# A change to a kernel

A Trainium2 kernel in raw Bass. Each change is traced through the code before it is run; then its result is given, and at the end why.

## The inputs

From the reference program:

~~~python
D_MODEL = 1024
BATCH = 1
SEQ = 256
DEPTH = 1
N_MEM = 256
ML_HEADS = 4
ML_DQK = 128
ML_DV = 256
ML_CHUNK = 64
ML_CONV = 4
FX_HEADS = 8
FX_DH = 128
FX_BLOCK = 128
CA_HEADS = 4
CA_DH = 256
N_EXPERTS = 32
TOP_K = 4
D_FF = D_MODEL
SWIGLU_LIMIT = 7.0
SWIGLU_ALPHA = 1.702
EPS = 1e-5
N_BRANCH = 3
ML_QK_W = ML_HEADS * ML_DQK
ML_V_W = ML_HEADS * ML_DV
FX_W = FX_HEADS * FX_DH
CA_W = CA_HEADS * CA_DH
BRANCH_W = 1024
SPLITS = (ML_QK_W, ML_QK_W, ML_V_W, ML_HEADS, ML_HEADS, ML_V_W,
          FX_W, FX_W, FX_W, FX_HEADS, CA_W, N_BRANCH * D_MODEL)
D_IN_PROJ = 2 * ML_QK_W + 2 * ML_V_W + 2 * ML_HEADS + 3 * FX_W + FX_HEADS + CA_W + N_BRANCH * D_MODEL
kernel_name = "hybrid_mlstm_fox_memxattn_moe"
_drawn_inputs = setup_inputs
def setup_inputs(seed: int = 0) -> dict:
    key = jax.random.key(seed)
    ks = jax.random.split(key, 24)
    f32 = jnp.float32
    nrm = lambda k, shape, s: jax.random.normal(k, shape, f32) * s
    Ld = DEPTH
    return {
        "x": nrm(ks[0], (BATCH, SEQ, D_MODEL), 1.0),
        "mem": nrm(ks[1], (BATCH, N_MEM, D_MODEL), 1.0),
        "norm_mix": 1.0 + nrm(ks[2], (Ld, D_MODEL), 0.1),
        "w_in": nrm(ks[3], (Ld, D_MODEL, D_IN_PROJ), D_MODEL ** -0.5),
        "b_ml_gates": jnp.concatenate([nrm(ks[4], (Ld, ML_HEADS), 0.1),
                                       3.0 + nrm(ks[5], (Ld, ML_HEADS), 0.5)], axis=-1),
        "conv_ml": nrm(ks[6], (Ld, ML_CONV, 2 * ML_QK_W), ML_CONV ** -0.5),
        "ml_head_norm": 1.0 + nrm(ks[7], (Ld, ML_V_W), 0.1),
        "b_fx_gate": 1.0 + nrm(ks[8], (Ld, FX_HEADS), 0.5),
        "norm_mem": 1.0 + nrm(ks[9], (Ld, D_MODEL), 0.1),
        "w_mem_kv": nrm(ks[10], (Ld, D_MODEL, 2 * CA_W), D_MODEL ** -0.5),
        "w_branch": nrm(ks[11], (Ld, N_BRANCH, BRANCH_W, D_MODEL), BRANCH_W ** -0.5),
        "w_out": nrm(ks[12], (Ld, D_MODEL, D_MODEL), D_MODEL ** -0.5),
        "norm_moe": 1.0 + nrm(ks[13], (Ld, D_MODEL), 0.1),
        "w_router": nrm(ks[14], (Ld, D_MODEL, N_EXPERTS), D_MODEL ** -0.5),
        "b_router": nrm(ks[15], (Ld, N_EXPERTS), 0.01),
        "w_exp_in": nrm(ks[16], (Ld, N_EXPERTS, D_MODEL, 2 * D_FF), D_MODEL ** -0.5),
        "b_exp_in": nrm(ks[17], (Ld, N_EXPERTS, 2 * D_FF), 0.01),
        "w_exp_out": nrm(ks[18], (Ld, N_EXPERTS, D_FF, D_MODEL), D_FF ** -0.5),
        "b_exp_out": nrm(ks[19], (Ld, N_EXPERTS, D_MODEL), 0.01),
        "norm_final": 1.0 + nrm(ks[20], (D_MODEL,), 0.1),
    }
def setup_inputs(seed=0):
    import zlib
    import numpy as np
    out = dict(_drawn_inputs(seed))
    spreads = {}
    factors = {'b_exp_in': 8.0, 'b_exp_out': 8.0}
    for name, (base, spread) in spreads.items():
        noise = np.random.default_rng([zlib.crc32(name.encode()), seed]).standard_normal(out[name].shape)
        drawn = base * np.exp(spread * noise) if base else spread * noise
        out[name] = __import__('jax').numpy.asarray(drawn.astype(out[name].dtype))
    for name, factor in factors.items():
        out[name] = (out[name] * factor).astype(out[name].dtype)
    return out
~~~

## The kernel

This version passes the check below. Parts that the changes do not touch are left out, as marked.

~~~python
import concourse.bass as bass
from concourse import mybir
from contextlib import ExitStack
F32 = mybir.dt.float32
F32R = mybir.dt.float32r
I32 = mybir.dt.int32
U32 = mybir.dt.uint32
ALU = mybir.AluOpType
ACT = mybir.ActivationFunctionType
AX = mybir.AxisListType
P = 128
D = 1024
KT = D // P
S = 256
TT = S // P
ML_H, ML_DV = 4, 256
FX_H, CA_H = 8, 4
NE, TOPK, FF = 32, 4, 1024
EPS = 1e-5
LIMIT, ALPHA = 7.0, 1.702
FX_SCALE = float(128) ** -0.5
ML_SCALE = float(128) ** -0.5
CA_SCALE = float(256) ** -0.5
UW = 512
HW = UW // 2
RING = 3
W1, W2 = 2 * FF // UW, D // UW
AHEAD = 9
CAP = 64
PUT_BANKS = (7, 4, 5, 2)
ROUNDS = S // CAP
C_QK, C_V, C_I, C_F, C_O = 0, 1024, 2048, 2052, 2056
C_FQ, C_FK, C_FV, C_FF, C_CQ, C_G = 3080, 4104, 5128, 6152, 6160, 7184
SEGMENTS = [("mlqk", "T"), ("mlv", "N"), ("mlo", "N"), ("fxq", "T"), ("fxk", "T"), ("fxv", "N"),
            ("mk", "T"), ("mv", "N"), ("caq", "T"), ("g0", "T"), ("b0", "T"), ("g1", "T"),
            ("b1", "T"), ("g2", "T"), ("b2", "T"), ("out", "N")]
UNITS = [(name, kind, j) for name, kind in SEGMENTS for j in range(2)]
SLOTS = [(name, kind, j, half) for name, kind, j in UNITS for half in range(2)]
ON_DVE = {"b0", "b1", "b2", "out"}
FIRST = {name: 4 * i for i, (name, _) in enumerate(SEGMENTS)}
LAST_B2 = FIRST["b2"] + 3
STAGES = {}
def _stage(slot, *work):
    STAGES.setdefault(slot, []).append(work)
for _i in range(4):
    _stage((0, 2, 4, 6)[_i], "conv", _i)
    _stage((1, 3, 5, 7)[_i], "conv_silu", _i)
_stage(1, "gate_tokens")
_stage(3, "gates")
_stage(4, "gate_logs")
_stage(5, "gate_sums")
_stage(7, "gate_columns")
_stage(18, "mem_turn")
for _h in range(ML_H):
    _stage(11 + _h, "ml_scores", _h)
    _stage(12 + _h, "ml_values", _h)
_stage(16, "ml_norm")
_stage(17, "ml_scale")
_stage(34, "ml_turn")
_stage(45, "split_fx")
_stage(53, "split_ca")
for _q in range(3):
    _stage(61 + _q, "turn_out", _q)
for _h in range(FX_H):
    _stage(24 + _h, "fx_scores", _h)
    _stage(25 + _h, "fx_turn", _h)
    _stage(26 + _h, "fx_values", _h)
for _h in range(CA_H):
    _stage(36 + _h, "ca_scores", _h)
    _stage(37 + _h, "ca_turn", _h)
    _stage(38 + _h, "ca_values", _h)
BANK_USERS = {
    4: [("x", 0), ("gtok", 0), ("gates", 0)] + [("ml_s", h) for h in range(4)] + [("mem", 0)]
       + [("fx_s", h) for h in range(8)] + [("ml_y", 0)] + [("ca_s", h) for h in range(4)]
       + [("moe", 0), ("moe", 3)],
    5: [("x", 1), ("gcol", 0)] + [("ml_m", h) for h in range(4)] + [("mem", 1)]
       + [("fx_p", h) for h in range(8)] + [("ml_y", 1)] + [("ca_p", h) for h in range(4)]
       + [("moe", 1)],
    6: [("x", 2)] + [("ml_n0", h) for h in range(4)] + [("mem", 2)]
       + [("fx_o", h) for h in range(8)] + [("ml_y", 2)] + [("ca_o", h) for h in range(4)]
       + [("moe", 2)],
    7: [("rows", 0), ("x", 3)] + [("ml_n1", h) for h in range(4)] + [("mem", 3), ("ml_y", 3)],
}
OUT_BANKS = (4, 5, 6, 4)
def turn(bank, user):
    return BANK_USERS[bank].index(user) + 1
def act_drains(i):
    return sum(SLOTS[n][0] not in ON_DVE for n in range(i + 1))
def dve_drains(i):
    return sum(SLOTS[n][0] in ON_DVE for n in range(i + 1))
def build(nc, x, mem, norm_mix, w_in, b_ml_gates, conv_ml, ml_head_norm, b_fx_gate, norm_mem,
          w_mem_kv, w_branch, w_out, norm_moe, w_router, b_router, w_exp_in, b_exp_in,
          w_exp_out, b_exp_out, norm_final, out):
    ctx = ExitStack()
    with ctx:
        def sb(name, shape, dt=F32):
            return ctx.enter_context(nc.sbuf_tensor(name, shape, dt))
        def sem(name):
            return ctx.enter_context(nc.semaphore(name))
        bank = [ctx.enter_context(nc.psum_tensor(f"bank{b}", [P, 512], F32)) for b in range(8)]
        xs = sb("xs", [P, TT, D])
        fxqT = sb("fxqT", [P, KT, S])
        yfxT = fxqT
        big_c = sb("big_c", [P, KT * (S + 3)])
        pre = big_c[:, :].rearrange("p (c s) -> p c s", c=KT)
        tn = big_c[:, 0:2 * D].rearrange("p (t d) -> p t d", t=TT)
        big_a = sb("big_a", [P, 2 * (D + 4)])
        xn = big_a[:, 0:2 * D].rearrange("p (t d) -> p t d", t=TT)
        num = big_a[:, :].rearrange("p (t h v) -> p t h v", t=TT, h=ML_H)
        gsig = big_a[:, 0:2 * D].rearrange("p (c s) -> p c s", c=KT)
        merged = sb("merged", [P, KT, S])
        qkT, kmT = merged, merged
        b1rows = merged[:, :, :].rearrange("p c s -> p (c s)")
        gfin = sb("gfin", [P, D])
        ident = sb("ident", [P, P])
        before = sb("before", [P, P])
        ones = sb("ones", [P, P])
        slots_f = sb("slots_f", [P, CAP * ROUNDS + CAP])
        eps = sb("eps", [P, 1])
        warm_dump = sb("warm_dump", [P, 4])
        rows = sb("rows", [64, P])
        cols = sb("cols", [P, 64])
        g_mix, g_mem, g_moe, g_head = (cols[:, 8 * i:8 * i + 8] for i in range(4))
        conv_c = cols[:, 32:64].rearrange("p (j c) -> p j c", j=4)
        wg = sb("wg", [P, KT, 16])
        gtok = sb("gtok", [P, TT, 16])
        bF = sb("bF", [12, 1])
        bI = sb("bI", [4, 1])
        wr = sb("wr", [P, KT, NE])
        br = sb("br", [P, NE])
        ss = sb("ss", [P, 2, 4])
        sq = sb("sq", [P, 2])
        std = sb("std", [P, 2, 4])
        rstd = sb("rstd", [P, 2, 4])
        mrun = sb("mrun", [4, S])
        acol = sb("acol", [P, TT, 4])
        floor = sb("floor", [P, TT, 4])
        p_a = sb("p_a", [P, 512])
        p_bt = sb("p_bt", [P, 1024])
        p_b, p_t = p_bt[:, 0:512], p_bt[:, 512:1024]
        b2rows = p_bt
        negmax = sb("negmax", [P, 2])
        esum = sb("esum", [P, 2])
        rsum = sb("rsum", [P, 2])
        den = sb("den", [P, TT, 4])
        rden = sb("rden", [P, TT, 4])
        fac = sb("fac", [P, TT, 4])
        msq = sb("msq", [P, TT, 4])
        tT = fxqT
        moe_a = fxqT[:, :, :].rearrange("p c s -> p (c s)")
        moe_b = big_a
        got = moe_a[:, 0:512]
        gotT = moe_a[:, 512:1024].rearrange("p (q h c) -> p q h c", q=4, h=2)
        aT = moe_a[:, 1024:1536].rearrange("p (q h c) -> p q h c", q=4, h=2)
        selWT = moe_a[:, 1536:1792].rearrange("p (t n) -> p t n", t=TT)
        gate, lin, sig, act_out = (moe_b[:, 512 * n:512 * (n + 1)] for n in range(4))
        weighted = [moe_a[:, 0:D], moe_a[:, D:2 * D]]
        yS = p_a[:, :]
        pick_e = sb("pick_e", [P, CAP])
        sel = sb("sel", [P, TT, CAP])
        selW = sb("selW", [P, TT, 2, CAP])
        logits = sb("logits", [P, TT, NE])
        top = sb("top", [P, TT, 8])
        topi = sb("topi", [P, TT, 8], U32)
        topf = sb("topf", [P, TT, 8])
        topw = sb("topw", [P, TT, TOPK])
        hot = p_a[:, 0:256].rearrange("p (t j e) -> p t j e", t=TT, j=TOPK)
        mask = sb("mask", [P, TT, NE])
        comb = sb("comb", [P, TT, NE + 2])
        rank = sb("rank", [P, TT, NE + 2])
        most = sb("most", [P, 1], I32)
        mixing = ExitStack()
        def part(name, shape, dt=F32):
            return mixing.enter_context(nc.sbuf_tensor(name, shape, dt))
        ring = [part(f"ring{b}", [P, KT, UW]) for b in range(RING)]
        fxkT = part("fxkT", [P, KT, S])
        square_dump = [fxkT[:, 4 * t:4 * t + 4, :].rearrange("p c s -> p (c s)") for t in range(TT)]
        fxv = part("fxv", [P, TT, D])
        mems = fxv
        big_b = part("big_b", [P, 2 * D])
        caqT = big_b[:, :].rearrange("p (c s) -> p c s", c=KT)
        fpre, fabs, fexp, fln, lf, grow, arow_, mrow_ = (big_b[0:12, S * n:S * (n + 1)] for n in range(8))
        ipre = grow[0:4, :]
        arow = arow_[0:4, :]
        mrow = mrow_[0:4, :]
        big_e = part("big_e", [P, TT * ML_H * (ML_DV + 1)])
        mval = big_e[:, :].rearrange("p (t h v) -> p t h v", t=TT, h=ML_H)
        vm = big_e[:, 0:2 * D].rearrange("p (t d) -> p t d", t=TT)
        pick = part("pick", [12, 12, P])
        fxmask = part("fxmask", [P, 384])
        cF = part("cF", [12, S])
        big_f = part("big_f", [P, 2 * D])
        sig_o = big_f[:, :].rearrange("p (t d) -> p t d", t=TT)
        ycaT = big_f[:, :].rearrange("p (c s) -> p c s", c=KT)
        o_hi, o_lo = (part(f"o_{n}", [P, KT, S], F32R) for n in ("hi", "lo"))
        h_hi, h_lo = (part(f"h_{n}", [P, KT, S], F32R) for n in ("hi", "lo"))
        w_hi = [part(f"w_hi{n}", [P, KT, HW], F32R) for n in range(2)]
        w_lo = [part(f"w_lo{n}", [P, KT, HW], F32R) for n in range(2)]
        mixing.close()
        place = [sb(f"place{b}", [P, KT // 2, 2 * UW]) for b in range(2 * W1 + W2)]
        w1_buf = [place[0:W1], place[W1 + W2:2 * W1 + W2]]
        w2_buf = place[W1:W1 + W2]
        weights_in = [sem(f"weights_in{b}") for b in range(RING)]
        first_half_in = sem("first_half_in")
        weights_rounded, weights_split = sem("weights_rounded"), sem("weights_split")
        w1_in = [[sem(f"w1_in{p}{j}") for j in range(W1)] for p in range(2)]
        w1_used = [[sem(f"w1_used{p}{j}") for j in range(W1)] for p in range(2)]
        w2_in = [sem(f"w2_in{j}") for j in range(W2)]
        w2_used = [sem(f"w2_used{j}") for j in range(W2)]
        o_rounded, o_split = sem("o_rounded"), sem("o_split")
        turned_rounded = sem("turned_rounded")
        scaled_act = sem("scaled_act")
        x_in = [sem(f"x_in{t}") for t in range(TT)]
        mem_in, rows_in, gatew_in, gateb_in = (sem(n) for n in ("mem_in", "rows_in", "gatew_in", "gateb_in"))
        router_in, b1_in, b2_in, final_in, out_sent = (sem(n) for n in ("router_in", "b1_in", "b2_in", "final_in", "out_sent"))
        consts = sem("consts")
        pool_step = sem("pool_step")
        proj_done = sem("proj_done")
        act_drained, dve_drained = sem("act_drained"), sem("dve_drained")
        filled = {b: sem(f"bank{b}_filled") for b in range(4, 8)}
        drained = {b: sem(f"bank{b}_drained") for b in range(4, 8)}
        squares = sem("squares")
        std_ready = sem("std_ready")
        scaled = sem("scaled")
        ml_ready = sem("ml_ready")
        pre_zero = sem("pre_zero")
        conv_sum, conv_sig, qk_ready = sem("conv_sum"), sem("conv_sig"), sem("qk_ready")
        gate_lin, gate_log, gates_ready = sem("gate_lin"), sem("gate_log"), sem("gates_ready")
        act_step = sem("act_step")
        col_ready = sem("col_ready")
        ml_arg, ml_exp, ml_masked = sem("ml_arg"), sem("ml_exp"), sem("ml_masked")
        ml_num, ml_ms, ml_std, ml_y = sem("ml_num"), sem("ml_ms"), sem("ml_std"), sem("ml_y")
        max_ready, exp_ready, prob_ready, pt_ready, y_ready = (sem(n) for n in ("max_ready", "exp_ready", "prob_ready", "pt_ready", "y_ready"))
        dve_step = sem("dve_step")
        tT_ready, logits_done, topm_ready, topw_exp = (sem(n) for n in ("tT_ready", "logits_done", "topm_ready", "topw_exp"))
        mask_ready, rank_done, route_ready = (sem(n) for n in ("mask_ready", "rank_done", "route_ready"))
        sel_ready, selW_ready, gather_done, got_ready = (sem(n) for n in ("sel_ready", "selW_ready", "gather_done", "got_ready"))
        got_turned, gotT_ready, pick_ready, act_turned, act_ready = (sem(n) for n in ("got_turned", "gotT_ready", "pick_ready", "act_turned", "act_ready"))
        sq_ready, rstd_ready = sem("sq_ready"), sem("rstd_ready")
        b1_zero, b2_zero, round_end = sem("b1_zero"), sem("b2_zero"), sem("round_end")
        selT_done, selWT_ready = sem("selT_done"), sem("selWT_ready")
        gate_ready, sig_ready, ffn_step, aT_ready = (sem(n) for n in ("gate_ready", "sig_ready", "ffn_step", "aT_ready"))
        yS_ready, put_done, put_added = (sem(n) for n in ("yS_ready", "put_done", "put_added"))
        moe_end, final_std, final_sq = (sem(n) for n in ("moe_end", "final_std", "final_sq"))
        final_scaled, final_rstd = sem("final_scaled"), sem("final_rstd")
        final_ready = [sem(f"final_ready{t}") for t in range(TT)]
        block = ctx.enter_context(nc.Block())
        def unit_source(name, j):
            base = {"mlqk": C_QK, "mlv": C_V, "mlo": C_O, "fxq": C_FQ, "fxk": C_FK, "fxv": C_FV,
                    "caq": C_CQ, "g0": C_G, "g1": C_G + D, "g2": C_G + 2 * D}
            if name in base:
                m, c = w_in[0], base[name]
            elif name in ("mk", "mv"):
                m, c = w_mem_kv[0], D * (name == "mv")
            elif name == "out":
                m, c = w_out[0], 0
            else:
                m, c = w_branch[0, int(name[1])], 0
            return m[:, c + UW * j:c + UW * (j + 1)].rearrange("(k p) n -> p k n", p=P)
        def for_rounds(eng, body):
            eng.wait_ge(route_ready, 1)
            busiest = eng.value_load(most[0:1, 0:1], min_val=0, max_val=S)
            body(0)
            with eng.If(busiest > CAP):
                with eng.Fori(1, ROUNDS) as r:
                    with eng.If(busiest > r * CAP):
                        body(r)
        @block.sync
        def _(sp):
# ... lines 270 to 274 left out
            def load_w1(e, p, j):
                w = w_exp_in[0, e:e + 1] if isinstance(e, int) else w_exp_in[0, bass.ds(e, 1)]
                part_, low = j // 2, D // 2 * (j % 2)
                src = w[:, low:low + D // 2, FF * part_:FF * (part_ + 1)].rearrange("e (k p) n -> p (e k) n", p=P)
                sp.dma_start(w1_buf[p][j][:, :, :], src).then_inc(w1_in[p][j], 16)
            def load_w2(e, j):
                w = w_exp_out[0, e:e + 1] if isinstance(e, int) else w_exp_out[0, bass.ds(e, 1)]
                src = w[:, FF // 2 * j:FF // 2 * (j + 1), :].rearrange("e (k p) n -> p (e k) n", p=P)
                sp.dma_start(w2_buf[j][:, :, :], src).then_inc(w2_in[j], 16)
            for u, (name, kind, j) in enumerate(UNITS):
                b = u % RING
                if u == 21:
                    sp.wait_ge(proj_done, FIRST["caq"] + 3)
                    load_w1(0, 0, RING)
                if u == 25:
                    sp.wait_ge(proj_done, FIRST["caq"] + 11)
                    load_w2(0, 0)
                if u == 30:
# ... lines 293 to 312 left out
            def load_w1_after(pair, e, p):
                for j in range(W1):
                    sp.wait_ge(w1_used[p][j], pair)
                    load_w1(e, p, j)
            def load_w2_after(n, e):
                for j in range(W2):
                    sp.wait_ge(w2_used[j], n)
                    load_w2(e, j)
            def load_pair(pair, e):
                for p in range(2):
                    load_w1_after(pair, e + p, p)
                    load_w2_after(pair * 2 + p, e + p)
            sp.wait_ge(proj_done, FIRST["b2"] + 4)
            load_w1(1, 1, 0)
            for u in range(len(UNITS) - RING, len(UNITS)):
# ... lines 328 to 351 left out
        def _(pool):
# ... lines 353 to 371 left out
            for h in range(ML_H):
                pool.wait_ge(ml_exp, h + 1)
                for n, c in enumerate((0, 256)):
                    pool.affine_select(out=p_b[:, c:c + P], in_=p_b[:, c:c + P], compare_op=ALU.is_ge,
                                       fill=0.0, base=0, pattern=[[1, P]],
                                       channel_multiplier=-1).then_inc(ml_masked, 1)
            pool.wait_ge(proj_done, FIRST["g1"] + 1)
            pool.memset(b2rows[:, :], 0.0).then_inc(b2_zero, 1)
            pool.wait_ge(o_split, 6)
            pool.memset(b1rows, 0.0).then_inc(b1_zero, 1)
        ALL_CONSTS = 9
        @block.scalar
        def _(act):
            act.dma_start(rows[0:8, :], norm_mix[0].rearrange("(r n) -> r n", n=P)).then_inc(rows_in, 16)
            act.dma_start(rows[8:16, :], norm_mem[0].rearrange("(r n) -> r n", n=P)).then_inc(rows_in, 16)
            warmed = [0]
            def warm(fun):
                act.activation(warm_dump[:, warmed[0]:warmed[0] + 1], eps[:, :], fun)
                warmed[0] += 1
            def square_sums(src, n, loaded):
                for t in range(TT):
                    act.wait_ge(loaded[t], 16)
                    act.activation(square_dump[t], src[:, t, :], ACT.Square, accum_out=ss[:, t, 0:1]).then_inc(squares, 1)
                act.wait_ge(squares, 2 * n + 2)
                act.activation(std[:, :, 0:1], ss[:, :, 0:1], ACT.Sqrt, bias=eps[:, 0:1],
                               scale=1.0 / D).then_inc(std_ready, 1)
            def round_turned(hi, user, g):
                for q in range(4):
                    act.wait_ge(filled[4 + q], turn(4 + q, (user, q)))
                    for c in range(2):
                        ins = act.activation(hi[:, 2 * q + c, :], bank[4 + q][:, S * c:S * (c + 1)], ACT.Copy,
                                             scale=g[:, 2 * q + c:2 * q + c + 1])
                    ins.then_inc(turned_rounded, 1)
# ... lines 405 to 416 left out
            act.wait_ge(consts, 1)
            warm(ACT.Sqrt)
            square_sums(xs, 0, x_in)
            round_weights(0)
# ... lines 421 to 425 left out
            def drain(i):
                name, kind, j, half = SLOTS[i]
                if name in ON_DVE:
                    return
                act.wait_ge(proj_done, i + 1)
                src = pair = bank[i % 4][:, :].rearrange("p (c s) -> p c s", c=2)
                c0, col = 4 * j + 2 * half, UW * j + HW * half
                fun, scale = ACT.Copy, 1.0
                if name == "mlqk":
                    dst, src = pre[:, c0:c0 + 2, 3:S + 3], pair
                elif name == "mlv":
                    dst = mval[:, :, 2 * j + half, 0:ML_DV]
                elif name == "mlo":
                    dst, fun = sig_o[:, :, col:col + HW], ACT.Sigmoid
                elif name == "fxq":
                    dst, src, scale = fxqT[:, c0:c0 + 2, :], pair, FX_SCALE
                elif name == "fxk":
                    dst, src = fxkT[:, c0:c0 + 2, :], pair
                elif name == "fxv":
                    dst = fxv[:, :, col:col + HW]
                elif name == "mk":
                    dst, src = kmT[:, c0:c0 + 2, :], pair
                elif name == "mv":
                    dst = vm[:, :, col:col + HW]
                elif name == "caq":
                    dst, src = caqT[:, c0:c0 + 2, :], pair
                else:
                    if name in ("g1", "g2"):
                        act.wait_ge(dve_drained, 4 * int(name[1]))
                    dst, src, fun = gsig[:, c0:c0 + 2, :], pair, ACT.Sigmoid
                act.activation(dst, src, fun, scale=scale).then_inc(act_drained, 1)
            def conv_silu(i):
                act.wait_ge(conv_sum, 8 * (i + 1))
                act.activation(p_b[:, :], p_a[:, :], ACT.Sigmoid).then_inc(conv_sig, 1)
            def gate_logs():
                act.wait_ge(gate_lin, 1)
                act.activation(fabs, fpre, ACT.Abs).then_inc(act_step, 1)
                act.wait_ge(act_step, 1)
                act.activation(fexp, fabs, ACT.Exp, scale=-1.0).then_inc(act_step, 1)
                act.wait_ge(act_step, 2)
                act.activation(fln, fexp, ACT.Ln, bias=1.0).then_inc(gate_log, 1)
            def gate_columns():
                act.wait_ge(filled[5], turn(5, ("gcol", 0)))
                col = bank[5][:, 0:16].rearrange("p (w t h) -> p w t h", w=2, t=TT)
                act.activation(acol[:, :, :], col[:, 0], ACT.Copy)
                act.activation(floor[:, :, :], col[:, 1], ACT.Exp, scale=-1.0).then_inc(drained[5], 1)
            def ml_scores(h):
                act.wait_ge(ml_arg, h + 1)
                act.wait_ge(drained[5], turn(5, ("ml_m", h)))
                if h:
                    act.wait_ge(drained[4], turn(4, ("ml_s", h - 1)))
                act.activation(p_b[:, 0:384], p_a[:, 0:384], ACT.Exp).then_inc(ml_exp, 1)
            def ml_values(h):
                for t in range(TT):
                    act.wait_ge(filled[6 + t], turn(6 + t, (f"ml_n{t}", h)))
                    act.activation(p_scr[ML_H * t + h], bank[6 + t][:, 0:ML_DV], ACT.Square,
                                   accum_out=ss[:, t, h:h + 1]).then_inc(ml_num, 1)
                    act.activation(num[:, t, h, :], bank[6 + t][:, 0:ML_DV + 1],
                                   ACT.Copy).then_inc(drained[6 + t], 1)
            p_scr = [big_b[:, ML_DV * (4 * t + h):ML_DV * (4 * t + h + 1)] for t in range(TT) for h in range(ML_H)]
            def ml_norm():
                act.wait_ge(ml_ms, 1)
                act.activation(std[:, :, :], msq[:, :, :], ACT.Sqrt, bias=eps[:, 0:1],
                               scale=1.0 / ML_DV).then_inc(ml_std, 1)
            def fx_scores(h):
                act.wait_ge(max_ready, h + 1)
                if h:
                    act.wait_ge(filled[5], turn(5, ("fx_p", h - 1)))
                act.activation(p_b[:, 0:128], p_a[:, 0:128], ACT.Exp, bias=negmax[:, 0:1],
                               accum_out=esum[:, 0:1]).then_inc(exp_ready, 1)
                act.activation(p_b[:, 128:384], p_a[:, 128:384], ACT.Exp, bias=negmax[:, 1:2],
                               accum_out=esum[:, 1:2]).then_inc(exp_ready, 1)
            def fx_turn(h):
                act.wait_ge(filled[5], turn(5, ("fx_p", h)))
                if h:
                    act.wait_ge(filled[6], turn(6, ("fx_o", h - 1)))
                act.activation(p_t[:, 0:384], bank[5][:, 0:384], ACT.Copy).then_inc(drained[5], 1)
            def fx_values(h):
                act.wait_ge(filled[6], turn(6, ("fx_o", h)))
                act.activation(yfxT[:, h, :], bank[6][:, 0:S], ACT.Copy).then_inc(drained[6], 1)
            def ca_scores(h):
                act.wait_ge(max_ready, FX_H + h + 1)
                if h:
                    act.wait_ge(filled[5], turn(5, ("ca_p", h - 1)))
                for t in range(TT):
                    ins = act.activation(p_b[:, S * t:S * (t + 1)], bank[4][:, S * t:S * (t + 1)], ACT.Exp,
                                         bias=negmax[:, t:t + 1], scale=CA_SCALE, accum_out=esum[:, t:t + 1])
                    ins.then_inc(drained[4] if t else exp_ready, 1)
            def ca_turn(h):
                act.wait_ge(filled[5], turn(5, ("ca_p", h)))
                if h:
                    act.wait_ge(filled[6], turn(6, ("ca_o", h - 1)))
                act.activation(p_t[:, :], bank[5][:, :], ACT.Copy).then_inc(drained[5], 1)
            def ca_values(h):
                act.wait_ge(filled[6], turn(6, ("ca_o", h)))
                act.activation(ycaT[:, 2 * h:2 * h + 2, :], bank[6][:, :].rearrange("p (c s) -> p c s", c=2),
                               ACT.Copy).then_inc(drained[6], 1)
            def mem_turn():
                round_turned(o_hi, "mem", g_mem)
            def ml_turn():
                act.wait_ge(proj_done, FIRST["mv"] + 4)
                round_turned(o_hi, "ml_y", g_head)
            def split_fx():
                act.wait_ge(proj_done, FIRST["b0"] + 4)
                act.activation(o_hi[:, :, :], yfxT[:, :, :], ACT.Copy).then_inc(o_rounded, 1)
            def split_ca():
                act.wait_ge(proj_done, FIRST["b1"] + 4)
                act.activation(o_hi[:, :, :], ycaT[:, :, :], ACT.Copy).then_inc(o_rounded, 1)
            def square_out(q):
                act.wait_ge(dve_drained, dve_drains(FIRST["out"] + q))
                for t in range(TT):
                    act.activation(sq_dump[:, t, q, :], xs[:, t, HW * q:HW * (q + 1)], ACT.Square,
                                   accum_out=ss[:, t, q:q + 1]).then_inc(squares, 1)
            sq_dump = tn.rearrange("p t (q c) -> p t q c", q=4)
            work = dict(conv_silu=conv_silu, gate_logs=gate_logs, gate_columns=gate_columns, mem_turn=mem_turn, ml_turn=ml_turn,
                        split_fx=split_fx, split_ca=split_ca, ml_scores=ml_scores,
                        ml_values=ml_values, ml_norm=ml_norm, fx_scores=fx_scores, fx_turn=fx_turn,
                        fx_values=fx_values, ca_scores=ca_scores, ca_turn=ca_turn,
                        ca_values=ca_values)
            for i in range(len(SLOTS)):
                if i != LAST_B2:
                    round_weights(i + 2)
                drain(i)
                if SLOTS[i][0] == "b2":
                    act.wait_ge(dve_drained, dve_drains(i))
                    c0 = 2 * (i - FIRST["b2"])
                    act.activation(h_hi[:, c0:c0 + 2, :], merged[:, c0:c0 + 2, :], ACT.Copy).then_inc(o_rounded, 1)
                if i == LAST_B2:
                    round_weights(i + 2)
                    warm(ACT.Sqrt)
                for name, *arg in STAGES.get(i, []):
                    if name in work:
                        work[name](*arg)
                if i > FIRST["out"]:
                    square_out(i - FIRST["out"] - 1)
                if i == 0:
                    act.dma_start(wr[:, :, :], w_router[0].rearrange("(k p) e -> p k e", p=P)).then_inc(router_in, 16)
                    act.dma_start(br[:, :], b_router[0].partition_broadcast(P)).then_inc(router_in, 16)
                if i == 44:
                    act.dma_start(gfin[:, :], norm_final.partition_broadcast(P)).then_inc(final_in, 16)
                    act.wait_ge(b2_zero, 1)
                    act.dma_start(b2rows[0:NE, :], b_exp_out[0]).then_inc(b2_in, 16)
                if i == 62:
                    act.wait_ge(b1_zero, 1)
                    act.dma_start(b1rows[0:NE, :], b_exp_in[0]).then_inc(b1_in, 16)
            square_out(3)
            act.wait_ge(sq_ready, 1)
            act.activation(std[:, :, 0:1].rearrange("p t o -> p (t o)"), sq[:, :], ACT.Sqrt, bias=eps[:, 0:1],
                           scale=1.0 / D).then_inc(std_ready, 1)
            warm(ACT.Exp)
            act.wait_ge(topm_ready, 1)
            for t in range(TT):
                act.activation(topw[:, t, :], top[:, t, 0:TOPK], ACT.Exp, bias=negmax[:, t:t + 1],
                               accum_out=esum[:, t:t + 1]).then_inc(topw_exp, 1)
            act.activation(tn[:, 1, :], xs[:, 1, :], ACT.Copy, scale=rstd[:, 1, 0:1]).then_inc(scaled_act, 1)
            def keep_gathered(k):
                act.wait_ge(gather_done, k)
                act.activation(got, bank[2][:, :], ACT.Copy).then_inc(got_ready, 1)
            def expert(r, n):
                act.wait_ge(gate_ready, n + 1)
                act.activation(sig, gate, ACT.Sigmoid, scale=ALPHA).then_inc(sig_ready, 1)
                keep_gathered(n + r + 2)
                act.wait_ge(selT_done, n + 1)
                act.activation(selWT, bank[6][:, 0:S].rearrange("p (t n) -> p t n", t=TT),
                               ACT.Copy).then_inc(selWT_ready, 1)
                act.wait_ge(act_turned, n + 1)
                act.activation(aT, bank[4][:, :].rearrange("p (q h c) -> p q h c", q=4, h=2),
                               ACT.Copy).then_inc(aT_ready, 1)
                act.wait_ge(w2_used[1], n + 1)
                act.activation(yS, bank[5][:, :], ACT.Copy).then_inc(yS_ready, 1)
            def experts(r):
                keep_gathered(r * (NE + 1) + 1)
                with act.Fori(0, NE // 2) as m:
                    for p in range(2):
                        expert(r, r * NE + m * 2 + p)
                act.wait_ge(got_ready, (r + 1) * (NE + 1))
                act.sem_inc(round_end, 1)
            for_rounds(act, experts)
            warm(ACT.Sqrt)
            act.wait_ge(moe_end, 1)
            for t in range(TT):
                act.activation(b1rows[:, D * t:D * (t + 1)], xs[:, t, :], ACT.Square, accum_out=ss[:, t, 0:1]).then_inc(final_sq, 1)
            act.wait_ge(final_sq, 2)
            act.activation(std[:, :, 0:1], ss[:, :, 0:1], ACT.Sqrt, bias=eps[:, 0:1], scale=1.0 / D).then_inc(final_std, 1)
            act.wait_ge(final_scaled, 2)
            act.wait_ge(final_rstd, 1)
            act.activation(tn[:, 1, :], weighted[1], ACT.Copy, scale=rstd[:, 1, 0:1]).then_inc(final_ready[1], 1)
        @block.vector
        def _(dve):
            steps = [0]
            def step(ins):
                steps[0] += 1
                ins.then_inc(dve_step, 1)
                dve.wait_ge(dve_step, steps[0])
            def scale_rows(src, dst, n):
                dve.wait_ge(std_ready, n + 1)
                step(dve.reciprocal(rstd[:, :, 0:1], std[:, :, 0:1]))
                for t in range(TT):
                    dve.tensor_scalar(dst[:, t, :], src[:, t, :], rstd[:, t, 0:1], None, ALU.mult).then_inc(scaled, 1)
            def split_turned(hi, lo, user, g, done):
                for q in range(4):
                    dve.wait_ge(turned_rounded, 4 * done + q + 1)
                    for c in range(2):
                        ins = dve.scalar_tensor_tensor(
                            out=lo[:, 2 * q + c, :], in0=bank[4 + q][:, S * c:S * (c + 1)],
                            scalar=g[:, 2 * q + c:2 * q + c + 1], in1=hi[:, 2 * q + c, :].bitcast(F32),
                            op0=ALU.mult, op1=ALU.subtract)
                    ins.then_inc(drained[4 + q], 1)
            def split_weights(i):
                if i >= len(SLOTS):
                    return
                dve.wait_ge(weights_rounded, i + 1)
                dve.tensor_tensor(w_lo[i % 2][:, :, :], ring[i // 2 % RING][:, :, HW * (i % 2):HW * (i % 2 + 1)],
                                  w_hi[i % 2][:, :, :].bitcast(F32), ALU.subtract).then_inc(weights_split, 1)
            dve.memset(pre[:, :, 0:3], 0.0).then_inc(pre_zero, 1)
            scale_rows(xs, xn, 0)
            dve.wait_ge(filled[7], turn(7, ("rows", 0)))
            dve.tensor_copy(cols[:, :], bank[7][:, 0:64]).then_inc(drained[7], 1)
            dve.wait_ge(drained[7], 1)
            split_weights(0)
            split_turned(h_hi, h_lo, "x", g_mix, 0)
            split_weights(1)
            def drain(i):
                name, kind, j, half = SLOTS[i]
                if name not in ON_DVE:
                    return
                dve.wait_ge(proj_done, i + 1)
                if name == "out":
                    cut = xs[:, :, UW * j + HW * half:UW * j + HW * (half + 1)]
                    dve.tensor_tensor(cut, bank[i % 4][:, :].rearrange("p (t c) -> p t c", t=TT), cut,
                                      ALU.add).then_inc(dve_drained, 1)
                    return
                c0 = 4 * j + 2 * half
                pair = bank[i % 4][:, :].rearrange("p (c s) -> p c s", c=2)
                if c0 == 0:
                    dve.wait_ge(act_drained, act_drains(i))
                if name == "b0":
                    dve.tensor_tensor(merged[:, c0:c0 + 2, :], pair, gsig[:, c0:c0 + 2, :], ALU.mult).then_inc(dve_drained, 1)
                    return
                step(dve.tensor_tensor(gsig[:, c0:c0 + 2, :], pair, gsig[:, c0:c0 + 2, :], ALU.mult))
                dve.tensor_tensor(merged[:, c0:c0 + 2, :], merged[:, c0:c0 + 2, :], gsig[:, c0:c0 + 2, :],
                                  ALU.add).then_inc(dve_drained, 1)
            def conv(i):
                dve.wait_ge(act_drained, i + 1)
                if i == 0:
                    dve.wait_ge(pre_zero, 1)
                else:
                    dve.wait_ge(qk_ready, i)
                for tap in range(4):
                    for c in range(2):
                        a = p_a[:, S * c:S * (c + 1)]
                        src = pre[:, 2 * i + c, tap:tap + S]
                        w = conv_c[:, tap, 2 * i + c:2 * i + c + 1]
                        if tap == 0:
                            ins = dve.tensor_scalar(a, src, w, None, ALU.mult)
                        else:
                            ins = dve.scalar_tensor_tensor(out=a, in0=src, scalar=w, in1=a, op0=ALU.mult, op1=ALU.add)
                        ins.then_inc(conv_sum, 1)
                    dve.wait_ge(conv_sum, 8 * i + 2 * tap + 2)
            def conv_silu(i):
                dve.wait_ge(conv_sig, i + 1)
                dve.tensor_tensor(qkT[:, 2 * i:2 * i + 2, :], p_a[:, :].rearrange("p (c s) -> p c s", c=2),
                                  p_b[:, :].rearrange("p (c s) -> p c s", c=2), ALU.mult).then_inc(qk_ready, 1)
            def gate_tokens():
                dve.wait_ge(filled[4], turn(4, ("gtok", 0)))
                dve.tensor_copy(gtok[:, :, :], bank[4][:, 0:16 * TT].rearrange("p (t g) -> p t g", t=TT)).then_inc(drained[4], 1)
            def gates():
                dve.wait_ge(gateb_in, 48)
                dve.wait_ge(filled[4], turn(4, ("gates", 0)))
                step(dve.tensor_scalar(ipre, bank[4][0:4, S:2 * S], bI[:, 0:1], None, ALU.add))
                dve.tensor_scalar(fpre, bank[4][0:12, 0:S], bF[:, 0:1], None, ALU.add).then_inc(gate_lin, 1)
            def gate_sums():
# ... lines 698 to 706 left out
                dve.tensor_tensor(mrow[:, :], mrun[:, :], cF[0:4, :], ALU.add).then_inc(drained[4], 1)
            def mem_turn():
                split_turned(o_hi, o_lo, "mem", g_mem, 1)
            def ml_scores(h):
                dve.wait_ge(filled[5], turn(5, ("ml_m", h)))
                if h == 0:
# ... lines 713 to 721 left out
                dve.scalar_tensor_tensor(out=p_t[:, 0:384], in0=bank[4][:, 0:384], scalar=ML_SCALE,
                                         in1=p_b[:, 0:384], op0=ALU.mult, op1=ALU.mult).then_inc(drained[4], 1)
            def ml_norm():
                dve.wait_ge(drained[6], turn(6, ("ml_n0", 3)))
                dve.wait_ge(drained[7], turn(7, ("ml_n1", 3)))
# ... lines 727 to 734 left out
                dve.tensor_tensor(msq[:, :, :], msq[:, :, :], rden[:, :, :], ALU.mult).then_inc(ml_ms, 1)
            def ml_scale():
                dve.wait_ge(ml_std, 1)
                step(dve.reciprocal(fac[:, :, :], std[:, :, :]))
                step(dve.tensor_tensor(fac[:, :, :], fac[:, :, :], rden[:, :, :], ALU.mult))
                dve.wait_ge(act_drained, act_drains(FIRST["mlo"] + 3))
                for t in range(TT):
                    for h in range(ML_H):
# ... lines 743 to 746 left out
            def ml_turn():
                split_turned(o_hi, o_lo, "ml_y", g_head, 2)
            def split_fx():
                dve.wait_ge(o_rounded, 1)
                dve.tensor_tensor(o_lo[:, :, :], yfxT[:, :, :], o_hi[:, :, :].bitcast(F32), ALU.subtract).then_inc(o_split, 1)
            def split_ca():
                dve.wait_ge(o_rounded, 2)
                dve.tensor_tensor(o_lo[:, :, :], ycaT[:, :, :], o_hi[:, :, :].bitcast(F32), ALU.subtract).then_inc(o_split, 1)
            def turn_out(q):
                b = OUT_BANKS[q]
                dve.wait_ge(filled[b], turn(b, ("moe", q)))
                for c in range(2):
                    ins = dve.tensor_scalar(tT[:, 2 * q + c, :], bank[b][:, S * c:S * (c + 1)],
                                            g_moe[:, 2 * q + c:2 * q + c + 1], None, ALU.mult)
                ins.then_inc(drained[b], 1)
            def normalise(cuts):
                step(dve.reciprocal(rsum[:, :], esum[:, :]))
                for t, (a, b) in enumerate(cuts):
                    dve.tensor_scalar(p_b[:, a:b], p_b[:, a:b], rsum[:, t:t + 1], None, ALU.mult).then_inc(prob_ready, 1)
            def fx_scores(h):
                dve.wait_ge(filled[4], turn(4, ("fx_s", h)))
                dve.tensor_tensor(p_a[:, 0:384], bank[4][:, 0:384], fxmask[:, :], ALU.add).then_inc(drained[4], 1)
                dve.wait_ge(drained[4], turn(4, ("fx_s", h)))
                step(dve.tensor_reduce(negmax[:, 0:1], p_a[:, 0:128], AX.X, ALU.max, negate=True))
                dve.tensor_reduce(negmax[:, 1:2], p_a[:, 128:384], AX.X, ALU.max, negate=True).then_inc(max_ready, 1)
                dve.wait_ge(exp_ready, 2 * h + 2)
                normalise(((0, 128), (128, 384)))
            def ca_scores(h):
                dve.wait_ge(filled[4], turn(4, ("ca_s", h)))
                step(dve.tensor_reduce(negmax[:, :], bank[4][:, :].rearrange("p (t m) -> p t m", t=TT), AX.X, ALU.max))
                dve.tensor_scalar(negmax[:, :], negmax[:, :], -CA_SCALE, None, ALU.mult).then_inc(max_ready, 1)
                dve.wait_ge(exp_ready, 2 * FX_H + h + 1)
                dve.wait_ge(drained[4], turn(4, ("ca_s", h)))
                normalise(((0, 256), (256, 512)))
            work = dict(conv=conv, conv_silu=conv_silu, gate_tokens=gate_tokens, gates=gates, gate_sums=gate_sums, mem_turn=mem_turn,
                        ml_scores=ml_scores, ml_norm=ml_norm, ml_scale=ml_scale,
                        ml_turn=ml_turn, fx_scores=fx_scores, ca_scores=ca_scores, split_fx=split_fx,
                        split_ca=split_ca, turn_out=turn_out)
            for i in range(len(SLOTS)):
# ... lines 786 to 789 left out
                if SLOTS[i][0] == "b2":
                    c0 = 2 * (i - FIRST["b2"])
                    dve.wait_ge(o_rounded, 3 + i - FIRST["b2"])
                    dve.tensor_tensor(h_lo[:, c0:c0 + 2, :], merged[:, c0:c0 + 2, :],
                                      h_hi[:, c0:c0 + 2, :].bitcast(F32), ALU.subtract).then_inc(o_split, 1)
# ... lines 795 to 840 left out
            def select(r, e):
                for t in range(TT):
                    ins = dve.tensor_scalar(sel[:, t, :], slots_f[:, bass.ds(r * CAP, CAP)], rank[:, t, bass.ds(e, 1)],
                                            None, ALU.is_equal)
                    ins.then_inc(sel_ready, 1)
            def select_weighted(r, e):
                for t in range(TT):
                    twice = slots_f[:, bass.ds(r * CAP, CAP)].unsqueeze(1).to_broadcast([P, 2, CAP])
                    ins = dve.tensor_scalar(selW[:, t, :, :], twice, rank[:, t, bass.ds(e, 1)],
                                            comb[:, t, bass.ds(e, 1)], ALU.is_equal, ALU.mult)
                    ins.then_inc(selW_ready, 1)
            def pick_expert(e):
                dve.tensor_copy(pick_e[:, :], ident[:, bass.ds(e, 1)].to_broadcast([P, CAP])).then_inc(pick_ready, 1)
            def take_turned(k):
                dve.wait_ge(got_turned, k)
                weights = g_moe.rearrange("p (h q) -> p q h", h=2)
                for h in range(2):
                    dve.tensor_tensor(gotT[:, :, h, :],
                                      bank[3][:, :].rearrange("p (q h c) -> p q h c", q=4, h=2)[:, :, h, :],
                                      weights[:, :, h].unsqueeze(2).to_broadcast([P, 4, CAP]),
                                      ALU.mult).then_inc(gotT_ready, 1)
# ... lines 862 to 913 left out
        def _(pe):
            mm = pe.matmul
            def claim(b, user):
                if turn(b, user) > 1:
                    pe.wait_ge(drained[b], turn(b, user) - 1)
            def turn_rows(src, user):
                for q in range(4):
                    claim(4 + q, (user, q))
                    for c in range(2):
                        for t in range(TT):
                            ins = pe.transpose(bank[4 + q][:, S * c + P * t:S * c + P * (t + 1)],
                                               src(t, 2 * q + c), ident[:, :])
                    ins.then_inc(filled[4 + q], 1)
# ... lines 927 to 931 left out
            def project(i):
# ... lines 933 to 947 left out
                for c in range(2):
                    tile = slice(P * c, P * (c + 1))
                    for k in range(KT):
                        if i == 0 and c == 0 and k % 2 == 0:
                            pe.wait_ge(drained[4 + k // 2], turn(4 + k // 2, ("x", k // 2)))
                        if i == FIRST["out"] and c == 0 and k % 2 == 0:
                            pe.wait_ge(o_split, 3 + k // 2)
                        if kind == "T":
# ... lines 956 to 974 left out
            def gates():
                claim(4, ("gates", 0))
                for t in range(TT):
                    pe.transpose(bank[4][0:12, P * t:P * (t + 1)], gtok[:, t, 0:12], ident[:, :])
                    ins = pe.transpose(bank[4][0:4, S + P * t:S + P * (t + 1)], gtok[:, t, 12:16], ident[:, :])
                ins.then_inc(filled[4], 1)
            def gate_columns():
                pe.wait_ge(drained[4], turn(4, ("gates", 0)))
                claim(5, ("gcol", 0))
                for w, row in enumerate((arow, mrow)):
                    for t in range(TT):
                        c = 8 * w + 4 * t
                        ins = pe.transpose(bank[5][:, c:c + 4], row[:, P * t:P * (t + 1)], ident[0:4, 0:4])
                ins.then_inc(filled[5], 1)
            def mem_turn():
                pe.wait_ge(scaled, 4)
                turn_rows(lambda t, c: mems[:, t, P * c:P * (c + 1)], "mem")
            def turn_out(q):
                b = OUT_BANKS[q]
                pe.wait_ge(dve_drained, dve_drains(FIRST["out"] + q))
                claim(b, ("moe", q))
                for c in range(2):
                    for t in range(TT):
                        ins = pe.transpose(bank[b][:, S * c + P * t:S * c + P * (t + 1)],
                                           xs[:, t, P * (2 * q + c):P * (2 * q + c + 1)], ident[:, :])
                ins.then_inc(filled[b], 1)
            def ml_scores(h):
                if h == 0:
                    pe.wait_ge(qk_ready, 4)
                claim(5, ("ml_m", h))
                mm(bank[5][:, 0:256], pick[0:4, h, :], mrun[:, :], start=True, stop=True).then_inc(filled[5], 1)
                claim(4, ("ml_s", h))
                mm(bank[4][:, 0:256], qkT[:, ML_H + h, 0:P], qkT[:, h, :], start=True, stop=True)
                mm(bank[4][:, 256:384], qkT[:, ML_H + h, P:S], qkT[:, h, P:S], start=True, stop=True).then_inc(filled[4], 1)
            def ml_values(h):
                pe.wait_ge(drained[4], turn(4, ("ml_s", h)))
                if h == 0:
                    pe.wait_ge(act_drained, act_drains(FIRST["mlv"] + 3))
                claim(6, ("ml_n0", h))
                mm(bank[6][:, 0:ML_DV + 1], p_t[:, 0:P], mval[:, 0, h, :], start=True, stop=True).then_inc(filled[6], 1)
                claim(7, ("ml_n1", h))
                mm(bank[7][:, 0:ML_DV + 1], p_t[:, P:S], mval[:, 0, h, :], start=True, stop=False)
                mm(bank[7][:, 0:ML_DV + 1], p_t[:, S:384], mval[:, 1, h, :], start=False, stop=True).then_inc(filled[7], 1)
            def ml_turn():
                pe.wait_ge(ml_y, 8)
                turn_rows(lambda t, c: num[:, t, c // 2, P * (c % 2):P * (c % 2 + 1)], "ml_y")
            def fx_scores(h):
                if h == 0:
                    pe.wait_ge(act_drained, act_drains(FIRST["fxk"] + 3))
                claim(4, ("fx_s", h))
                mm(bank[4][:, 0:128], fxqT[:, h, 0:P], fxkT[:, h, 0:P], start=True, stop=False)
                mm(bank[4][:, 0:128], pick[:, 4 + h, :], cF[:, 0:P], start=False, stop=True)
                mm(bank[4][:, 128:384], fxqT[:, h, P:S], fxkT[:, h, :], start=True, stop=False)
                mm(bank[4][:, 128:384], pick[:, 4 + h, :], cF[:, :], start=False, stop=True).then_inc(filled[4], 1)
            def fx_turn(h):
                pe.wait_ge(prob_ready, 2 * h + 2)
                claim(5, ("fx_p", h))
                for q in range(3):
                    ins = pe.transpose(bank[5][:, P * q:P * (q + 1)], p_b[:, P * q:P * (q + 1)], ident[:, :])
                ins.then_inc(filled[5], 1)
            def fx_values(h):
                pe.wait_ge(drained[5], turn(5, ("fx_p", h)))
                if h == 0:
                    pe.wait_ge(act_drained, act_drains(FIRST["fxv"] + 3))
                claim(6, ("fx_o", h))
                mm(bank[6][:, 0:S], fxv[:, 0, P * h:P * (h + 1)], p_t[:, 0:S], start=True, stop=False)
                mm(bank[6][:, P:S], fxv[:, 1, P * h:P * (h + 1)], p_t[:, S:384], start=False, stop=True).then_inc(filled[6], 1)
            def ca_scores(h):
                if h == 0:
                    pe.wait_ge(act_drained, act_drains(FIRST["caq"] + 3))
                claim(4, ("ca_s", h))
                for t in range(TT):
                    for k in range(2):
                        ins = mm(bank[4][:, S * t:S * (t + 1)], caqT[:, 2 * h + k, P * t:P * (t + 1)],
                                 kmT[:, 2 * h + k, :], start=(k == 0), stop=(k == 1))
                ins.then_inc(filled[4], 1)
            def ca_turn(h):
                pe.wait_ge(prob_ready, 2 * (FX_H + h) + 2)
                claim(5, ("ca_p", h))
                for m in range(2):
                    for t in range(TT):
                        ins = pe.transpose(bank[5][:, S * m + P * t:S * m + P * (t + 1)],
                                           p_b[:, S * t + P * m:S * t + P * (m + 1)], ident[:, :])
                ins.then_inc(filled[5], 1)
            def ca_values(h):
                pe.wait_ge(drained[5], turn(5, ("ca_p", h)))
                claim(6, ("ca_o", h))
                for c in range(2):
                    for m in range(2):
                        col = 256 * h + P * c
                        ins = mm(bank[6][:, S * c:S * (c + 1)], vm[:, m, col:col + P], p_t[:, S * m:S * (m + 1)],
                                 start=(m == 0), stop=(m == 1))
                ins.then_inc(filled[6], 1)
            work = dict(gate_tokens=gate_tokens, gates=gates, gate_columns=gate_columns, mem_turn=mem_turn, ml_scores=ml_scores,
                        ml_values=ml_values, ml_turn=ml_turn, turn_out=turn_out, fx_scores=fx_scores, fx_turn=fx_turn,
                        fx_values=fx_values, ca_scores=ca_scores, ca_turn=ca_turn, ca_values=ca_values)
            for i in range(len(SLOTS)):
# ... lines 1072 to 1076 left out
            def score(t, k0, k1):
                for k in range(k0, k1):
                    ins = mm(bank[t][:, 0:NE], tT[:, k, P * t:P * (t + 1)], wr[:, k, :],
                             start=(k == 0), stop=(k == KT - 1))
                return ins
# ... lines 1082 to 1096 left out
            def both_halves(o, lhsT, low, high, start, stop):
                mm(o[0:CAP, :], lhsT, low, start=start, stop=stop)
                return mm(o[CAP:P, :], lhsT, high, start=start, stop=stop)
            def gather(k):
                pe.wait_ge(sel_ready, k)
                for t in range(TT):
                    ins = both_halves(bank[2], sel[:, t, :], tn[:, t, 0:512], tn[:, t, 512:D], t == 0, t == TT - 1)
                ins.then_inc(gather_done, 1)
            def turn_gathered(k):
                pe.wait_ge(got_ready, k)
                for q in range(4):
                    ins = pe.transpose(bank[3][:, P * q:P * (q + 1)], got[:, P * q:P * (q + 1)], ident[:, :])
                ins.then_inc(got_turned, 1)
# ... lines 1110 to 1155 left out
            def experts(r):
                gather(r * (2 * (NE + 2)) + 2)
                turn_gathered(r * (NE + 1) + 1)
                with pe.Fori(0, NE // 2) as m:
                    for p in range(2):
                        expert(r, r * (NE // 2) + m, p)
                pe.wait_ge(gotT_ready, (r + 1) * (2 * (NE + 1)))
                pe.wait_ge(put_added, (r + 1) * (4 * NE) + 4)
            for_rounds(pe, experts)
_INS = ["x", "mem", "norm_mix", "w_in", "b_ml_gates", "conv_ml", "ml_head_norm", "b_fx_gate", "norm_mem",
        "w_mem_kv", "w_branch", "w_out", "norm_moe", "w_router", "b_router", "w_exp_in", "b_exp_in",
        "w_exp_out", "b_exp_out", "norm_final"]
def kernel(**inputs):
# ... lines 1169 to 1173 left out
    for name in _INS:
        a = np.ascontiguousarray(inputs[name])
        arrays[f"in_{name}"] = a
        args.append(nc.dram_tensor(f"in_{name}", a.shape, mybir.dt.from_np(a.dtype), kind="ExternalInput").ap())
    args.append(nc.dram_tensor("out_x", (1, S, D), F32, kind="ExternalOutput").ap())
# ... lines 1179 to 1182 left out
~~~

## The check

Each version is built for the chip and then run in the instruction-level simulator with its race detector on. The run must end, and the outputs must be finite and agree with the reference within bounds. A version can fail by a data race, a semaphore race, a deadlock, NaN or inf, wrong values, a read of memory that it has not written, or a refusal by the build. The simulator fills memory that was never written with NaN and refuses most reads of bytes that still belong to an earlier tile.

## Change 1, to the kernel above

~~~diff
--- before.py
+++ after.py
@@ -50,12 +50,12 @@
 _stage(4, "gate_logs")
 _stage(5, "gate_sums")
 _stage(7, "gate_columns")
-_stage(18, "mem_turn")
+_stage(19, "mem_turn")
 for _h in range(ML_H):
-    _stage(11 + _h, "ml_scores", _h)
-    _stage(12 + _h, "ml_values", _h)
-_stage(16, "ml_norm")
-_stage(17, "ml_scale")
+    _stage(12 + _h, "ml_scores", _h)
+    _stage(13 + _h, "ml_values", _h)
+_stage(17, "ml_norm")
+_stage(18, "ml_scale")
 _stage(34, "ml_turn")
 _stage(45, "split_fx")
 _stage(53, "split_ca")
@@ -117,7 +117,7 @@
         ones = sb("ones", [P, P])
         slots_f = sb("slots_f", [P, CAP * ROUNDS + CAP])
         eps = sb("eps", [P, 1])
-        warm_dump = sb("warm_dump", [P, 4])
+        warm_dump = sb("warm_dump", [P, 8])
         rows = sb("rows", [64, P])
         cols = sb("cols", [P, 64])
         g_mix, g_mem, g_moe, g_head = (cols[:, 8 * i:8 * i + 8] for i in range(4))
@@ -558,6 +558,8 @@
                         work[name](*arg)
                 if i > FIRST["out"]:
                     square_out(i - FIRST["out"] - 1)
+                if i == FIRST["fxq"] - 1:
+                    warm(ACT.Exp)
                 if i == 0:
                     act.dma_start(wr[:, :, :], w_router[0].rearrange("(k p) e -> p k e", p=P)).then_inc(router_in, 16)
                     act.dma_start(br[:, :], b_router[0].partition_broadcast(P)).then_inc(router_in, 16)
~~~

### Trace

1. Hunks in order.
 - Stage table: `mem_turn` 18→19, `ml_scores` 11+h→12+h, `ml_values` 12+h→13+h, `ml_norm` 16→17, `ml_scale` 17→18. This affects banks 4 to 7, p_a, p_b, p_t, num (big_a), p_scr (big_b), ss, std and o_hi/o_lo, plus the ml_* semaphores, filled/drained, turned_rounded and scaled.
 - `warm_dump` goes from [P, 4] to [P, 8], which is 16 more bytes per partition.
 - The ScalarE slot loop gets `warm(ACT.Exp)` at i == 11, since FIRST["fxq"] is 12.

2. Slot numbers: mlqk 0-3, mlv 4-7, mlo 8-11, fxq 12-15, fxk 16-19, fxv 20-23, mk 24-27, mv 28-31, caq 32-35. New stages: 12 {ml_scores 0}, 13 {ml_values 0, ml_scores 1}, 14 {values 1, scores 2}, 15 {values 2, scores 3}, 16 {values 3}, 17 {ml_norm}, 18 {ml_scale}, 19 {mem_turn}. Within a slot the append order is the old one: values(h-1), then scores(h). Nothing else sits in 12 to 19, and the next stage is `fx_scores` 0 at 24.

3. Does the order of bank users still match BANK_USERS? Bank 4 has x, gtok (1), gates (3), ml_s 0..3 (12-15), mem (19), fx_s (24 on). Bank 5 has x, gcol (7), ml_m, mem, fx_p. Bank 6 has x, ml_n0 0..3 (13-16), mem, fx_o (26). Bank 7 has rows, x, ml_n1, mem, ml_y (34). The order is unchanged, so every `turn(...)` value stands. For example, turn(4, ("mem", 0)) is 8, and `claim` waits drained[4] ≥ 7, met after ml_s 3 is drained.

4. Does mem_turn still precede the overwrite of its source? `mems = fxv`, and PE transposes `mems[:, t, P * c:P * (c + 1)]`. ScalarE writes fxv first in drain(20), `dst = fxv[:, :, col:col + HW]`. In iteration 19 ScalarE runs drain(19) and then `round_turned(o_hi, "mem", g_mem)`, which waits filled[4], filled[5], filled[6] and filled[7] at the mem turns. Each `ins.then_inc(filled[4 + q], 1)` hangs on the last transpose of its bank, and matmuls complete in program order. All 32 transposes have therefore finished before drain(20) is issued. One slot later this would fail; at 19 it holds. PE itself waits `scaled` ≥ 4, so the DVE scaling is complete too.

5. Are o_hi and o_lo ready for mk at slot 24? The waits of `project` are left out. Printed orders bound the issue: DVE runs split_turned at stage 19, ahead of later slots' work, and ScalarE rounds in iteration 19 before `round_weights(24)` in iteration 22. The semaphore values a mem consumer could use, drained[4..7] and turned_rounded, are unchanged: mem gives turned_rounded 5..8, with `4 * done + q + 1` and done = 1. ml_turn at 34 keeps `act.wait_ge(proj_done, FIRST["mv"] + 4)` = 32 before rewriting o_hi.

6. First trip, h = 0. PE waits qk_ready ≥ 4, produced by the fourth conv_silu at 7. It fills bank 5, then bank 4. DVE waits filled[5]; its argument code is partly left out. ScalarE waits ml_arg ≥ 1 and drained[5], then writes p_b from p_a. Pool's `affine_select` follows `ml_exp`. DVE ends by writing p_t and incrementing drained[4]. At 13 PE waits drained[4] for ml_s 0, and act_drained ≥ 8, which slots 0-7 gave long ago. It then fills bank 6 and bank 7. ScalarE squares into p_scr[0] and p_scr[4] and copies to num.
 Middle trip, h = 2 (slots 14 and 15): `act.wait_ge(drained[4], turn(4, ("ml_s", 1)))` protects p_b. Last trip, h = 3: scores at 15, values at 16, ml_norm at 17 waiting both banks' last drains. The same producer is one slot earlier in each pair.

7. Do any shared buffers gain a new user in the shifted window? 
 - merged/qkT is read by PE through 15 and overwritten as kmT at 24; ScalarE has seen filled[6] and filled[7] of ml_n 3 by then.
 - mval in big_e is last read at 16, and vm overwrites it at 28.
 - p_scr in big_b is written at 13-16; caqT comes at 32, also from ScalarE. The gate rows arow and mrow were read by PE before `filled[5]` gcol, which ScalarE waited for at 7.
 - fxkT and fxqT are not ml operands.
 - p_a, p_b, p_t are next wanted at 24-25.
 - sig_o is complete after 12 drains; ml_scale waits for exactly that and reads at 18, while ycaT is written at 38.
 No collision appears.

8. Could std or ss be clobbered? ml_values writes ss columns 0..3, and `ml_norm` writes std after ml_ms. The mem scaling reads rstd and std; its place in the DVE loop is left out. It did not move, and DVE reached it by 18 before, because PE's mem_turn feeds DVE's own split_turned. If it is among iterations before 17, DVE's `ml_ms` follows it. If it were at 17 or 18 it would meet ml_norm's std column differently than before; square_sums is not printed inside the loop, so its std belongs to the prelude. This is a residual risk, not evidence of one.

9. Deadlock? ScalarE at i does round_weights(i+2), drain(i), stages; DVE and PE use the same table. Every moved item shifted by one on all engines, so relative waits stay. Parity changes against the ring of units, but printed sync-engine waits name proj_done, w1_used or w2_used, not stages, and no ml step waits on weight DMA. PE's mem_turn claims need only ml drains from 12-16.

10. The added warm: `act.activation(warm_dump[:, n:n+1], eps[:, :], fun)`. Visible calls are Sqrt at the start, Exp at 11, Sqrt at LAST_B2, Exp, then Sqrt: columns 0..4. Without widening, column 4 would fall outside; 8 columns hold it. eps was written by Pool and covered by `act.wait_ge(consts, 1)` in so far as the first warm reads it too. Nobody reads warm_dump. Its neighbours are iteration 11's drain, a Sigmoid with its own increment, and round_weights(13) of iteration 12. SBUF in and out are legal for ScalarE, and the trick only moves the table switch.

11. Space. Common tensors: xs, fxqT and merged 24,576; big_c 8,288; big_a 8,224; gfin 4,096; the rest 15,968, giving 61,152. Mixing parts: ring 49,152; fxkT, fxv, big_b 24,576; big_e 8,224; pick 6,144; fxmask 1,536; cF 1,024; big_f 8,192; o and h pairs 32,768; w_hi/w_lo 32,768, giving 164,384. The ten place buffers need 163,840, less than the mixing part they overlay. The total of 225,536 becomes 225,552, under the 229,376 bytes the Trainium skill gives as active. That page's 208 KiB after the descriptor scratch is already exceeded by the passing code, so this build does not reserve it all; fewer than 3,824 bytes remain, by whatever it still reserves. Both the ring and place regions start at the same byte, so the overlay relation is preserved: place[3] covers fxkT and fxv, and place[4] covers big_b and most of big_e.

12. Are the early expert loads safe? load_w1(0, 0, 3) waits proj_done 35 and load_w2(0, 0) waits 43. Moved work ends at 19, earlier than either.

13. Weighing. No certain or likely fault was found. The riskiest access is PE's read of mems at 19 against the fxv drain at 20, closed by `act.wait_ge(filled[4 + q], turn(4 + q, (user, q)))` ahead of it on the same queue. Left-out lines carry a small remainder. The forecast is a pass.

Verdict before the run: it passes the check (chance of passing: 94 in 100).

### Result

The version passed the check.

## Why change 1 passed

A near version failed with a data race:

~~~text
RaceCondition: Single-core race (core 0)
WRITE(fxv) without proper synchronization with prior op READ(fxv) which is PE instruction #1090, but this WRITE is only synchronized with PE instructions through #1089.
Prior Instruction I-3311 :  PE Matmult wait:S[bank4_drained]>=7 out=[dt.float32@bank4_set:[[512, 128], [1, 128]]] in=[dt.float32@ident_set:[[128, 128], [1, 128]], dt.float32@fxv_set:[[2048, 128], [1, 128]]] start_tensor_calc=True stop_tensor_calc=True is_transpose=True tile_size=(128, 128) tile_position=(0, 0) 
[cut]
~~~

From that version to this one:

~~~diff
--- before.py
+++ after.py
@@ -51,5 +51,5 @@
 _stage(5, "gate_sums")
 _stage(7, "gate_columns")
-_stage(20, "mem_turn")
+_stage(19, "mem_turn")
 for _h in range(ML_H):
     _stage(12 + _h, "ml_scores", _h)
~~~

The easiest place to break is `mems = fxv`: the transposes of `mem_turn` read the bytes that the fxv drains overwrite. Slot 20 is the first fxv slot. In the ScalarE loop `drain(i)` comes before the stages of the same i, and its only guard for fxv is `act.wait_ge(proj_done, i + 1)`.

With `_stage(19, "mem_turn")`, `round_turned` runs in iteration 19. Its `act.wait_ge(filled[4 + q], turn(4 + q, (user, q)))` waits for the last transpose of each bank, so all reads of `mems` are done before drain(20) writes.

With `_stage(20, "mem_turn")`, drain(20) is issued before those waits. The message says so: the WRITE(fxv) is ordered through PE #1089 only, while the READ(fxv) is PE #1090. That read is an `is_transpose` matmult on bank4 with `wait:S[bank4_drained]>=7`, which equals turn(4, ("mem", 0)) - 1 = 7, so it is the first transpose of `mem_turn`. #1089 is likely the last matmul of project(20); the PE loop that would show this is left out.

The deciding rule comes from the code and the message: an engine's write into aliased bytes that another engine reads needs a wait that covers the last earlier read. The Trainium skill's tensor engine page supports letting one increment on the last transpose cover the earlier ones, since matmuls complete in program order.

On a chip. No chip run of this version is shown, and a pass in the simulator leaves that open.

The trace in hindsight. The forecast was right. Step 4 decided it, naming `mems = fxv`, drain(20) and the `filled` waits, and "One slot later this would fail" is what the near run shows.

False details:
- Step 4, "All 32 transposes": 4 q × 2 c × 2 t = 16.
- Step 10, "round_weights(13) of iteration 12": iteration 12 calls round_weights(14); 13 belongs to iteration 11.

The byte totals of step 11 recount correctly. Steps 5, 6 and 8 rest partly on left-out lines, as does step 10's claim that Pool wrote eps. The pass settles, for the simulator, the open doubts about the mk operands, std in step 8 and the space left.

To carry over. When a stage that reads an aliased buffer moves to a later slot, find the first slot whose drain overwrites those bytes. Check whether the draining engine waits for the reads before that drain, given that the drain precedes the stages within a slot.
